# A change to a kernel

A Trainium2 kernel in Tile. Each change is traced through the code before it is run; then its result is given, and at the end why.

## The inputs

From the reference program:

~~~python
D_MODEL = 1024
BATCH = 1
SEQ = 512
DEPTH = 2
D_FF = 4 * D_MODEL
EPS = 1e-6
NEG_BIG = -1e30
M_HEADS = 4
M_DIM = D_MODEL // 16
M_WIDTH = M_HEADS * M_DIM
M_CONV = 4
M_CHUNK = 128
A_HEADS = 4
A_DIM = D_MODEL // 16
A_WIDTH = A_HEADS * 2 * A_DIM
ROT_DIM = A_DIM // 4
ROPE_THETA = 500000.0
Q_BLOCK = 128
H_HEADS = 4
H_DK = D_MODEL // 16
H_DV = D_MODEL // 16
H_WIDTH = H_HEADS * H_DV
H_CHUNK = 64
D_MIX = M_WIDTH + A_WIDTH + H_WIDTH
M_COLS = 4 * M_WIDTH + 2 * M_HEADS
A_COLS = 3 * A_WIDTH
H_COLS = 4 * H_WIDTH
D_IN = M_COLS + A_COLS + H_COLS
kernel_name = 'hymba_style_mlstm_diffattn_hgrn2'
_drawn_inputs = setup_inputs
def setup_inputs(seed: int = 0) -> dict:
    key = jax.random.key(seed)
    ks = jax.random.split(key, 20)
    f32 = jnp.float32
    nrm = lambda k, shp, s: jax.random.normal(k, shp, f32) * s
    f_bias = jnp.broadcast_to(jnp.linspace(3.0, 6.0, M_HEADS, dtype=f32), (DEPTH, M_HEADS))
    mlstm_gate_b = jnp.stack([nrm(ks[4], (DEPTH, M_HEADS), 0.1), f_bias + nrm(ks[5], (DEPTH, M_HEADS), 0.1)], axis=1)
    return {
        'x': jax.random.normal(ks[0], (BATCH, SEQ, D_MODEL), f32),
        'norm1_g': 1.0 + nrm(ks[1], (DEPTH, D_MODEL), 0.02),
        'w_in': nrm(ks[2], (DEPTH, D_MODEL, D_IN), D_MODEL ** -0.5),
        'mlstm_conv_w': nrm(ks[3], (DEPTH, M_CONV, 2 * M_WIDTH), M_CONV ** -0.5),
        'mlstm_gate_b': mlstm_gate_b,
        'mlstm_norm_g': 1.0 + nrm(ks[6], (DEPTH, M_DIM), 0.02),
        'diff_q_norm_g': 1.0 + nrm(ks[7], (DEPTH, A_DIM), 0.02),
        'diff_k_norm_g': 1.0 + nrm(ks[8], (DEPTH, A_DIM), 0.02),
        'diff_lambda': nrm(ks[9], (DEPTH, 4, A_DIM), 0.1),
        'diff_subln_g': 1.0 + nrm(ks[10], (DEPTH, 2 * A_DIM), 0.02),
        'hgrn_lb_param': nrm(ks[11], (DEPTH, H_HEADS * H_DK), 1.0),
        'hgrn_norm_g': 1.0 + nrm(ks[12], (DEPTH, H_DV), 0.02),
        'w_out': nrm(ks[13], (DEPTH, D_MIX, D_MODEL), D_MIX ** -0.5),
        'norm2_g': 1.0 + nrm(ks[14], (DEPTH, D_MODEL), 0.02),
        'w_up': nrm(ks[15], (DEPTH, D_MODEL, D_FF), D_MODEL ** -0.5),
        'w_down': nrm(ks[16], (DEPTH, D_FF, D_MODEL), D_FF ** -0.5),
    }
def setup_inputs(seed=0):
    import zlib
    import numpy as np
    out = dict(_drawn_inputs(seed))
    spreads = {}
    factors = {'mlstm_norm_g': 8.0,
     'diff_q_norm_g': 4.968,
     'diff_k_norm_g': 4.705,
     'diff_subln_g': 4.471,
     'hgrn_lb_param': 3.101,
     'hgrn_norm_g': 8.0}
    for name, (base, spread) in spreads.items():
        noise = np.random.default_rng([zlib.crc32(name.encode()), seed]).standard_normal(out[name].shape)
        drawn = base * np.exp(spread * noise) if base else spread * noise
        out[name] = __import__('jax').numpy.asarray(drawn.astype(out[name].dtype))
    for name, factor in factors.items():
        out[name] = (out[name] * factor).astype(out[name].dtype)
    return out
~~~

## The kernel

This version passes the check below. Parts that the changes do not touch are left out, as marked.

~~~python
import math
from contextlib import ExitStack
import concourse.bass as bass
import concourse.tile as tile
from concourse import mybir
from concourse._compat import with_exitstack
F32 = mybir.dt.float32
F32R = mybir.dt.float32r
U8 = mybir.dt.uint8
AF = mybir.ActivationFunctionType
ALU = mybir.AluOpType
AX = mybir.AxisListType
P = 128
D = 1024
T = 512
NT = T // P
KT = D // P
DEPTH = 2
DFF = 4 * D
EPS = 1e-6
NEG = -1e30
LEVELS = (1, 2, 4, 8, 16, 32, 64)
C_IDENT, C_TRI, C_UM, C_NM, C_BO, C_COS, C_SIN = 0, 128, 256, 384, 896, 898, 930
C_N = 962
S4 = 1024
WP = 1056
WARM = 2
RB = 3
COLS = dict(mq=0, mk=256, mv=512, mo=768, aq=1032, ak=1544, av=2056, hq=2568, hf=2824, hi=3080)
def const_arrays():
    import numpy as np
    c = np.zeros((P, C_N), np.float32)
    r = np.arange(P)
    c[:, C_IDENT:C_IDENT + P] = np.eye(P)
    c[:, C_TRI:C_TRI + P] = r[:, None] <= r[None, :]
    c[:, C_UM:C_UM + P] = np.where(r[:, None] <= r[None, :], 0.0, -NEG)
    c[:, C_NM + 384:C_NM + 512] = np.where(r[None, :] <= r[:, None], 0.0, NEG)
    c[:64, C_BO] = 1.0
    c[64:, C_BO + 1] = 1.0
    half = 8
    inv = (np.float32(500000.0) ** (-np.arange(half, dtype=np.float32) / np.float32(half))).astype(np.float32)
    ang = (np.arange(T, dtype=np.float32)[:, None] * inv[None, :]).astype(np.float32)
    for base, f in ((C_COS, np.cos), (C_SIN, np.sin)):
        tab = f(ang.astype(np.float64)).astype(np.float32).reshape(NT, P, half)
        c[:, base:base + NT * half] = tab.transpose(1, 0, 2).reshape(P, NT * half)
    m = np.zeros((P, len(LEVELS), 64), np.float32)
    for li, n in enumerate(LEVELS):
        blk = np.arange(64) // n
        m[:, li] = ((r[:, None] // n) == 2 * blk[None, :])
    return c, m
@with_exitstack
def hybrid_kernel(ctx, tc, x, norm1_g, w_in, conv_w, gate_b, mlstm_g, qn_g, kn_g, lam_v, subln_g,
                  lb_param, hgrn_g, w_out, norm2_g, w_up, w_down, cst, msk, out):
    nc = tc.nc
    nc.scalar.preload_act_table_set('natural_log_exp_and_others')
    pool = ctx.enter_context(tc.tile_pool(name="main", bufs=1))
    pp = ctx.enter_context(tc.tile_pool(name="ps", bufs=1, space=bass.MemoryType.PSUM))
    uid = [0]
    def sb(shape, tag, dt=F32, bufs=1):
        uid[0] += 1
        return pool.tile(shape, dt, name=f"{tag}_{uid[0]}", tag=tag, bufs=bufs)
    def ps(tag):
        uid[0] += 1
        return pp.tile([P, 512], F32, name=f"p{tag}_{uid[0]}", tag=tag, bufs={"mm": 4, "hx": 1, "ax": 2, "pv": 1}[tag])
    act = nc.scalar.activation
    V = nc.vector
    mm = nc.tensor.matmul
    xs = [pool.tile([P, D], F32, name=f"x{i}", tag=f"x{i}") for i in range(NT)]
    cs = pool.tile([P, C_N], F32, name="cst", tag="cst")
    big = pool.tile([P, 15 * S4], F32, name="big", tag="big")
    def view(v, shape):
        if len(shape) == 1:
            return v
        names = "abcd"[:len(shape)]
        kw = {k: d for k, d in zip(names[1:], shape[1:])}
        return v.rearrange(f"p ({' '.join(names)}) -> p {' '.join(names)}", **kw)
    def slab(a, n, shape=None, off=0):
        return view(big[:, a * S4 + off:a * S4 + off + n], shape or (n,))
    def pair(tag, dt=F32):
        return sb([P, 2 * S4], tag, dt)
    with tc.high_priority():
        nc.sync.dma_start(out=cs[:, 0:P], in_=cst[:, 0:P])
        for a in range(2):
            nc.sync.dma_start(out=xs[0][:, a * 512:(a + 1) * 512], in_=x[0, 0:P, a * 512:(a + 1) * 512])
        warm = slab(14, 512)
        V.memset(warm, 0.0)
        wp = ps("pv")
        for _ in range(WARM):
            mm(wp, warm[:, 0:P], warm, start=True, stop=True)
    def load_x(i):
        nc.sync.dma_start(out=xs[i], in_=x[0, i * P:(i + 1) * P, :])
    mk = pool.tile([P, len(LEVELS), 64], U8, name="msk", tag="msk")
    ident = cs[:, C_IDENT:C_IDENT + P]
# ... lines 94 to 97 left out
    sel = pool.tile([P, 4], F32R, name="sel", tag="sel")
    def bc(ap, n):
        return ap.unsqueeze(len(ap.shape)).broadcast_to(list(ap.shape) + [n])
    def rep(ap, n):
        return ap.unsqueeze(1).broadcast_to([ap.shape[0], n] + list(ap.shape[1:]))
    def flat(t):
        names = "abcd"[:len(t.shape) - 1]
        return t if len(names) == 1 else t.rearrange(f"p {' '.join(names)} -> p ({' '.join(names)})")
    def rsqrt_mean(ss, n, width):
        v = sb([P, width], f"rv{width}", bufs=4 - width // 8)
        y = sb([P, width], f"ry{width}", bufs=4 - width // 8)
        t = sb([P, width], f"rt{width}", bufs=4 - width // 8)
        V.tensor_scalar(v, ss, 1.0 / n, EPS, op0=ALU.mult, op1=ALU.add)
        act(t, v, AF.Ln)
        act(y, t, AF.Exp, scale=-0.5)
        V.tensor_mul(t, y, y)
        V.tensor_mul(t, t, v)
        V.tensor_scalar(t, t, -0.5, 1.5, op0=ALU.mult, op1=ALU.add)
        V.tensor_mul(y, y, t)
        return y
    def sigmoid(dst, src, neg=-1.0):
        act(dst, src, AF.Exp, scale=neg)
        act(dst, dst, AF.Ln, bias=1.0)
        act(dst, dst, AF.Exp, scale=-1.0)
    def load_params(l):
        R = 25
        rows = sb([R, P], "r2", bufs=RB)
        q = nc.sync
        q.dma_start(out=rows[0:16], in_=conv_w[l].rearrange("j (c p) -> (j c) p", p=P))
# ... lines 127 to 137 left out
        def finish():
            pt = ps("hx")
# ... lines 140 to 151 left out
            for w in range(2):
# ... lines 153 to 157 left out
                V.tensor_mul(tb[:, 3], sin, rep(g1, NT))
                tabs.append(tb)
            V.tensor_mul(lv[:, 0], lv[:, 0], lv[:, 1])
            V.tensor_mul(lv[:, 1], lv[:, 2], lv[:, 3])
# ... lines 162 to 166 left out
            V.tensor_scalar(nlam, nlam, -lambda_init, 0.0, op0=ALU.add, op1=ALU.add)
            sm = sb([P, DEPTH, 2], "lbsm", bufs=2)
            lr = pc[:, 21:25].rearrange("p (d c) -> p d c", c=2)
            mx = sb([P, 2], "lbmx")
            V.tensor_max(mx, lr[:, 0], lr[:, 1])
            V.tensor_sub(sm, lr, rep(mx, DEPTH))
            act(sm, sm, AF.Exp)
            V.tensor_add(mx, sm[:, 0], sm[:, 1])
            V.reciprocal(mx, mx)
            V.tensor_mul(sm, sm, rep(mx, DEPTH))
            lb = sb([P, 2, 2], "lb", bufs=2)
            V.tensor_copy(lb[:, 0], sm[:, 0])
            for d in range(1, l + 1):
                V.tensor_add(lb[:, 0], lb[:, 0], sm[:, d])
            V.tensor_sub(lb[:, 0], lb[:, 0], sm[:, 0])
            V.tensor_scalar(lb[:, 1], lb[:, 0], -1.0, 1.0, op0=ALU.mult, op1=ALU.add)
            return dict(pc=pc, tabs=tabs, nlam=nlam, lb=lb, gb=gb)
        return finish
    gcols = {}
    def load_gains(l):
        rows = sb([2 * KT, P], "r2", bufs=RB)
        for a, g in enumerate((norm1_g, norm2_g)):
            nc.scalar.dma_start(out=rows[a * KT:(a + 1) * KT], in_=g[l].rearrange("(k p) -> k p", p=P))
        pt = ps("hx")
        nc.tensor.transpose(pt[:, 0:2 * KT], rows, ident[0:2 * KT, 0:2 * KT])
        gcols[l] = sb([P, 2 * KT], "gcol", bufs=2)
        V.tensor_copy(gcols[l], pt[:, 0:2 * KT])
    def panel(src, n, gain, prio=None, queue=nc.sync):
        w = src.shape[0] // P * n
        raw = sb([P, WP], "wraw", bufs=2)
        hi = sb([P, WP], "whi", F32R, bufs=3)
        lo = sb([P, WP], "wlo", F32R, bufs=3)
        def v3(t):
            return t[:, 0:w].rearrange("p (k n) -> p k n", n=n)
        with tc.high_priority(prio):
            queue.dma_start(out=v3(raw), in_=src.rearrange("(k p) n -> p k n", p=P))
            if gain is None:
                for a in range(0, w, w // 2):
                    ch = slice(a, a + w // 2)
                    nc.scalar.copy(hi[:, ch], raw[:, ch])
                    V.tensor_sub(lo[:, ch], raw[:, ch], hi[:, ch].bitcast(F32))
            else:
                l, c0 = gain
                for k in range(w // n):
                    ch = slice(k * n, (k + 1) * n)
                    g = gcols[l][:, c0 + k:c0 + k + 1]
                    act(hi[:, ch], raw[:, ch], AF.Copy, scale=g)
                    V.scalar_tensor_tensor(lo[:, ch], raw[:, ch], g, hi[:, ch].bitcast(F32),
                                           op0=ALU.mult, op1=ALU.subtract)
        return v3(hi), v3(lo)
    def nat_mm(pt, n, sh, sl, wh, wl, kts, first, last):
        nk = len(kts)
        for j, (a, b) in enumerate(kts):
            mm(pt[:, :n], sh(a), wh[:, b], start=first and j == 0, stop=False)
            mm(pt[:, :n], sh(a), wl[:, b], start=False, stop=False)
            mm(pt[:, :n], sl(a), wh[:, b], start=False, stop=last and j == nk - 1)
    def t_mm(pt, wh, wl, c, hh, hl, tok, first, last):
        col = slice(c * P, (c + 1) * P)
        for k in range(4):
            mm(pt, wh[:, k, col], hh[:, k, tok], start=first and k == 0, stop=False)
            mm(pt, wh[:, k, col], hl[:, k, tok], start=False, stop=False)
            mm(pt, wl[:, k, col], hh[:, k, tok], start=False, stop=last and k == 3)
    def by_tok(t, i):
        return lambda k: t[k // 4][:, k % 4, i * P:(i + 1) * P]
    def by_tile(t, i):
        return lambda k: t[:, i, k]
    def mean_sq(i, ss, scratch, a):
        c = slice(a * 512, a * 512 + 512)
        act(scratch, xs[i][:, c], AF.Square, accum_out=ss[:, a:a + 1])
        if a == 0:
            return None
        v = sb([P, 1], "nv", bufs=4)
        V.tensor_scalar(v, ss[:, 0:1], ss[:, 1:2], 1.0 / D, op0=ALU.add, op1=ALU.mult)
        V.tensor_scalar(v, v, EPS, 0.0, op0=ALU.add, op1=ALU.add)
        return v
    def rsqrt(y, v):
        t = sb([P, 1], "nt", bufs=4)
        act(t, v, AF.Ln)
        act(y, t, AF.Exp, scale=-0.5)
        V.tensor_scalar(t, y, y, v, op0=ALU.mult, op1=ALU.mult)
        V.tensor_scalar(t, t, -0.5, 1.5, op0=ALU.mult, op1=ALU.add)
        V.tensor_mul(y, y, t)
    def split_T(i, hh, hl, a):
        pt = ps("ax")
        for k in range(4):
            nc.tensor.transpose(pt[:, k * P:(k + 1) * P], xs[i][:, (a * 4 + k) * P:(a * 4 + k + 1) * P], ident)
        pv = pt.rearrange("p (k t) -> p k t", k=4)
        dh = hh[a][:, :, i * P:(i + 1) * P]
        nc.scalar.copy(dh, pv)
        V.tensor_sub(hl[a][:, :, i * P:(i + 1) * P], pv, dh.bitcast(F32))
    def hgrn_levels(st):
        q, f, k = st["q"], st["f"], st["k"]
        DG = slab(0, 2 * S4, (2, 8, P))
        yc, yd = st["yc"], st["yd"]
        qts = [view(yc[:, S4:], (2, 512)), view(yd[:, S4:], (2, 512))]
        E, at = {1: f}, 0
        for m in (2, 4, 8, 16, 32, 64, P):
            n = T // m
            E[m] = view(yd[:, at:at + 2 * n], (2, n))
            at += 2 * n
        def half(t, w, m):
            return flat(t).rearrange("p (b w m) -> p b w m", w=2, m=m)[:, :, w]
        def ends(m, w):
            return flat(E[m]).rearrange("p (b w) -> p b w", w=2)[:, :, w]
        def pads(n):
            for g in range(2):
                rw = slice(g * 64, g * 64 + 64)
                nc.scalar.copy(qts[n % 2][rw, g].rearrange("p (b m) -> p b m", m=LEVELS[n]), half(q, 1, LEVELS[n])[rw])
        def first():
            for b in range(2):
                nc.gpsimd.memset(qts[b][64:128, 0], 0.0)
                nc.gpsimd.memset(qts[b][0:64, 1], 0.0)
            qk = slab(7, S4, (2, T))
            V.tensor_mul(qk, q, k)
            V.tensor_mul(q, q, f)
            pads(0)
            dp = ps("hx")
            for p in range(2):
                for j in range(NT):
                    c = (p * 4 + j) * 2
                    mm(dp[:, c:c + 2], qk[:, p, j * P:(j + 1) * P], bones, start=True, stop=True)
            dd = sb([P, 2, 8], "mgt")
            V.tensor_copy(flat(dd), dp[:, 0:16])
# ... lines 290 to 293 left out
        def level(n):
            def go():
                m = LEVELS[n]
                for p in range(2):
                    pt = ps(("hx", "ax")[p])
                    for j in range(NT):
                        mm(pt[:, j * P:(j + 1) * P], k[:, p, j * P:(j + 1) * P],
                           qts[n % 2][:, :, p * 256 + j * 64:p * 256 + (j + 1) * 64], start=True, stop=True)
                    dst = DG[:, p].rearrange("p r (b w m) -> p r b w m", w=2, m=m)[:, :, :, 1]
                    V.copy_predicated(dst, rep(mk[:, n].rearrange("p (b m) -> p b m", m=m), 8),
                                      pt.rearrange("p (r b m) -> p r b m", r=8, m=m))
# ... lines 305 to 309 left out
        kT = [slab(2, 512, (4, P), off=512 * a) for a in range(2)]
        k0, q3 = (slab(3, 2 * P, (2, P), off=2 * P * a) for a in range(2))
        def far():
            for p in range(2):
                V.tensor_scalar(k0[:, p], k[:, p, 0:P], E[P][:, p, 1:2], 0.0, op0=ALU.mult, op1=ALU.add)
                V.tensor_scalar(q3[:, p], q[:, p, 3 * P:], E[P][:, p, 2:3], 0.0, op0=ALU.mult, op1=ALU.add)
            for a in range(2):
                pt = ps(("hx", "ax")[a])
                for p in range(2):
                    tiles = (k[:, p, 0:P], k[:, p, 2 * P:3 * P]) if a == 0 else (k0[:, p], k[:, p, P:2 * P])
                    for i, t in enumerate(tiles):
                        nc.tensor.transpose(pt[:, (2 * p + i) * P:(2 * p + i + 1) * P], t, ident)
                nc.scalar.copy(flat(kT[a]), pt)
        st["blocks"] = DG, kT, q3
        first()
        steps.extend([level(n) for n in range(len(LEVELS))] + [far])
    def hgrn_out(st, mixH):
        DG, (k128, k256), q3 = st["blocks"]
        q, v, sg = st["q"], st["hv"], st["sg"]
        states = slab(4, 768, (6, P))
        nc.gpsimd.memset(states, 0.0)
        for n, base in ((4, 0), (2, 4)):
            pt = ps("hx")
# ... lines 333 to 345 left out
        ss = sb([P, NT, 4], "hss")
        sq = view(st["yd"][:, 0:S4], (NT, 256))
        for j in range(NT):
            po = ps("hx")
# ... lines 350 to 368 left out
    def mlstm_gates(st):
# ... lines 370 to 372 left out
        t1 = sb([P, NT, 4], "mg1")
        t2 = sb([P, NT, 4], "mg2")
# ... lines 375 to 377 left out
        act(t1, t1, AF.Exp, scale=-1.0)
        act(lf, t1, AF.Ln, bias=1.0)
# ... lines 380 to 382 left out
        V.tensor_scalar(t2, fg, 0.0, 0.0, op0=ALU.min, op1=ALU.add)
# ... lines 384 to 388 left out
        fp = ps("hx")
        mm(fp[:, 0:16], tri, flat(lf), start=True, stop=False)
        mm(fp[:, 0:16], tri[:, P - 1:P].broadcast_to([P, P]), flat(pf), start=False, stop=True)
        F = sb([P, NT, 4], "mF")
# ... lines 393 to 395 left out
        tp = ps("hx")
        for j in range(NT):
            nc.tensor.transpose(tp[0:4, j * P:(j + 1) * P], c[:, j], ident)
        rows = [st["yc"][0:4, S4:S4 + T], st["yc"][0:4, S4 + T:]]
# ... lines 400 to 405 left out
        M = rows[cur]
# ... lines 407 to 410 left out
        np_ = ps("hx")
# ... lines 412 to 415 left out
        act(em, em, AF.Exp, scale=-1.0)
# ... lines 417 to 424 left out
        return dict(c=c, M=M2, em=em, we=we)
    def mlstm_conv(st, prm):
        raw, cv = st["raw"], st["cv"]
        w = prm["pc"]
        for c in range(4):
            def wt(j):
                return w[:, j * 4 + c:j * 4 + c + 1]
            V.tensor_scalar(cv[:, c], raw[:, c], wt(3), 0.0, op0=ALU.mult, op1=ALU.add)
# ... lines 433 to 445 left out
    def mlstm(st, gs, mixM, done):
# ... lines 447 to 450 left out
        C = slab(7, 260, (2, 130))
        far = slab(7, 520, (2, 2, 2, 65), off=260)
        nc.gpsimd.memset(C, 0.0)
        pt = ps("ax")
# ... lines 455 to 460 left out
        pt = ps("hx")
# ... lines 462 to 470 left out
            pt = ps("hx")
# ... lines 472 to 475 left out
        off = (0, 256, 384, 640)
        ss = sb([P, NT, 4], "mss")
        for h in range(4):
            g, t = h % 2, h // 2
            mb = ps("ax")
# ... lines 481 to 483 left out
            PT = slab(0, 768, off=768 * (h % 2))
# ... lines 485 to 491 left out
                sp = ps(("hx", "ax")[j % 2])
                mm(sp[:, 0:n], kz[:, g, t, j * P:(j + 1) * P], cv[:, t, j * P:j * P + n], start=True, stop=True)
                V.tensor_mul(PT[:, off[j]:off[j] + n], sp[:, 0:n], PT[:, off[j]:off[j] + n])
            po = ps("pv")
# ... lines 496 to 515 left out
        with tc.high_priority():
            y = rsqrt_mean(flat(ss), 64, 16)
            for i in range(NT):
# ... lines 519 to 521 left out
                done(i)
    def qk_tile(pt, i, r, tab, raw):
        with tc.high_priority():
            act(flat(raw), pt, AF.Copy, scale=r)
# ... lines 526 to 535 left out
        V.tensor_add(x2, t[:, 2], t[:, 3])
    def k_turn(raw, dst, gcol):
        tp = ps("ax")
        rf = flat(raw)
        for h in range(4):
            nc.tensor.transpose(tp[:, h * P:(h + 1) * P], rf[:, h * P:(h + 1) * P], ident)
        act(dst, tp.rearrange("p (h t) -> p h t", h=4), AF.Copy, scale=gcol)
    def attention(st, prm):
        kT, qn, qz, v = st["kT"], st["q_nat"], st["qz"], st["av"]
        tiles = {}
# ... lines 546 to 548 left out
        def q_turn(i, a):
            tp = ps("hx")
            rf = qn[:, i].rearrange("p g d -> p (g d)")
            for h in range(2):
                cols = slice((2 * a + h) * P, (2 * a + h + 1) * P)
                nc.tensor.transpose(tp[:, h * P:(h + 1) * P], rf[:, cols], ident)
            tv = tp[:, 0:2 * P].rearrange("p (h t) -> p h t", h=2)
            for c in range(2):
                rw = slice(c * 64, c * 64 + 64)
                act(qz[rw, a, :, c], tv[rw], AF.Copy, scale=prm["pc"][rw, 18:19])
# ... lines 559 to 561 left out
                tiles[i] = (ps("pv"), sb([P, 4, 2], "als", bufs=2), sb([P, 4, 2], "anm", bufs=2))
# ... lines 563 to 565 left out
                sp = ps("ax")
# ... lines 567 to 580 left out
            tp = ps("ax")
# ... lines 582 to 604 left out
        q_turn(0, 1)
        mixed = None
        for u, unit in enumerate(units):
            if u + 1 < len(units):
                scores(*units[u + 1])
                i, h = units[u + 1]
                if h % 2 and i + 1 < NT:
                    q_turn(i + 1, h // 2)
            turn = values(*unit)
            if mixed:
                mixed()
            mixed = turn
        late.append(mixed)
    def mix_T(src, nb, dh, dl, gcol, tag="hx"):
        tp = ps(tag)
        for b in range(nb):
            nc.tensor.transpose(tp[:, b * P:(b + 1) * P], src[:, b * P:(b + 1) * P], ident)
        tv = tp[:, 0:nb * P].rearrange("p (b t) -> p b t", b=nb)
        act(dh, tv, AF.Copy, scale=gcol)
        V.scalar_tensor_tensor(dl, tv, gcol, dh.bitcast(F32), op0=ALU.mult, op1=ALU.subtract)
    jobs = []
    prms = {}
    layers = []
    late = []
    steps = []
    def add_layer(l):
        S = {}
        layers.append(S)
        tags = [("h0", "h1", "h2", "h3"), ("ya", "yb", "yc", "yd")]
        HT, YT = tags[l % 2], tags[1 - l % 2]
        Y = dict(zip(("ya", "yb", "yc", "yd"), YT))
        def norm1(i, cols):
            if i == 0 and cols.start == 0:
                S["hh"] = [sb([P, 4, T], y, F32R) for y in HT[0:2]]
                S["hl"] = [sb([P, 4, T], y, F32R) for y in HT[2:4]]
                S["ss"] = sb([P, NT, 2], "nss", bufs=2)
                S["r"] = sb([P, NT], "nr", bufs=2)
                S["nr"] = sb([P, NT], "nnr", bufs=2)
            a = cols.start // 512
            with tc.high_priority():
                split_T(i, S["hh"], S["hl"], a)
        def norm1_scale(i, cols):
            a = cols.start // 512
            v = mean_sq(i, S["ss"][:, i], slab(8 + i, 512, off=512 * a), a)
            if a == 1:
                r = S["r"][:, i:i + 1]
                rsqrt(r, v)
                V.tensor_scalar(S["nr"][:, i:i + 1], r, -1.0, 0.0, op0=ALU.mult, op1=ALU.add)
        S["norm1"] = norm1, norm1_scale
        def rows_R():
            S["R"] = sb([P, T], "R")
            pt = ps("hx")
            for i in range(NT):
                mm(pt[:, i * P:(i + 1) * P], S["r"][:, i:i + 1].broadcast_to([P, P]), ident, start=True, stop=True)
            V.tensor_copy(S["R"], pt)
        def start(l=l):
            if l == 0:
                for n, f in enumerate(S["norm1"]):
                    for i in range(NT):
                        for c in range(0, D, 512):
                            if n == 0:
                                f(i, slice(c, c + 512))
                            else:
                                late.append(lambda f=f, i=i, c=c: f(i, slice(c, c + 512)))
            if l == 0:
                prms[0] = prms[0]()
            S["prm"] = prms[l]
            late.append(rows_R)
            for y in ("ya", "yb", "yc", "yd"):
                S[y] = pair(Y[y])
            for n, y, a in (("q", "ya", 0), ("f", "ya", 1), ("k", "yb", 1)):
                S[n] = view(S[y][:, a * S4:(a + 1) * S4], (2, T))
            S["hv"] = slab(5, S4, (NT, 256))
            S["sg"] = slab(6, S4, (NT, 256))
            S["mixH"] = slab(7, S4, (NT, 256))
            S["kT"] = view(pair("kT"), (4, T))
            S["q_nat"] = slab(8, 2 * S4, (NT, 8, 64))
            S["kz"] = slab(8, 2 * S4, (2, 2, T))
            S["qz"] = view(S["ya"][:, S4:2 * S4], (2, 2, 2, P))
            S["av"] = slab(10, 2 * S4, (4, T))
            S["raw"] = slab(0, 2 * S4, (4, T))
            S["cv"] = slab(3, 2 * S4, (4, T))
            S["osig"] = view(S["yc"][:, 0:S4], (NT, 256))
            S["mixM"] = slab(6, S4, (NT, 256))
            S["vx"] = view(S["yd"][:, 0:1040], (NT, 4, 65))
        def mix_operands(name, tags, nk):
            if len(tags) == 1:
                t = pair(tags[0], F32R)
                S[name] = [view(t[:, a * S4:(a + 1) * S4], (NT, nk, P)) for a in (0, 1)]
            else:
                S[name] = [view(pair(t, F32R), (NT, nk, P)) for t in tags]
        def nat_group(c0, n, evac, first=None, after=None):
            pts = {}
            npan = KT * n // 1024 if n == 512 else 2
            kk = KT // npan
            for a in range(npan):
                def go(w, a=a):
                    if a == 0 and first:
                        first()
                    for i in range(NT):
                        if a == 0:
                            pts[i] = ps("mm")
                        nat_mm(pts[i], n, by_tok(S["hh"], i), by_tok(S["hl"], i), *w,
                               [(a * kk + k, k) for k in range(kk)], a == 0, a == npan - 1)
                        if a == npan - 1:
                            evac(pts[i], i)
                    if a == npan - 1 and after:
                        after()
                jobs.append((w_in[l, a * kk * P:(a + 1) * kk * P, c0:c0 + n], n, (l, a * kk), go))
        def t_group(w, g0, c0, hs, evac, halves=1, after=None):
            pts = {}
            for a in range(2):
                def go(wt, a=a):
                    hh, hl = hs()
                    for th in range(halves):
                        tok = slice(th * T // halves, (th + 1) * T // halves)
                        for c in range(2):
                            if a == 0:
                                pts[c, th] = ps("mm")
                            pt = pts[c, th][:, 0:T // halves]
                            t_mm(pt, *wt, c, hh[a], hl[a], tok, a == 0, a == 1)
                            if a == 1:
                                evac(pt, c, tok)
                    if a == 1 and after:
                        after()
                jobs.append((w[l, a * 512:(a + 1) * 512, c0:c0 + 256], 256, (l, g0 + 4 * a), go))
        def t_panel(c0, evac, after=None):
            t_group(w_in, 0, c0, lambda: (S["hh"], S["hl"]), evac, 1, after)
        def ev_hihg(pt, i):
            with tc.high_priority():
                r = S["r"][:, i:i + 1]
                act(S["hv"][:, i], pt[:, 0:256], AF.Copy, scale=r)
                sigmoid(S["sg"][:, i], pt[:, 256:512], S["nr"][:, i:i + 1])
                V.scalar_tensor_tensor(S["sg"][:, i], pt[:, 256:512], r, S["sg"][:, i], op0=ALU.mult, op1=ALU.mult)
        def ev_hq(pt, c, _):
            if l == 0 and c == 0:
                V.tensor_add(sel, ident[:, 0:4], ident[:, 32:36])
                mf = slab(13, len(LEVELS) * 64, (len(LEVELS), 64))
                nc.sync.dma_start(out=mf, in_=msk)
                V.tensor_copy(mk, mf)
            with tc.high_priority():
                V.tensor_mul(pt, pt, S["R"])
                sigmoid(S["q"][:, c], pt)
                V.tensor_mul(S["q"][:, c], S["q"][:, c], pt)
        def ev_hf(pt, c, _):
            lb = S["prm"]["lb"]
            with tc.high_priority():
                V.tensor_mul(pt, pt, S["R"])
                sigmoid(S["f"][:, c], pt)
                sigmoid(S["k"][:, c], pt, 1.0)
                V.tensor_scalar(S["f"][:, c], S["f"][:, c], lb[:, 1, c:c + 1], lb[:, 0, c:c + 1], op0=ALU.mult, op1=ALU.add)
                V.tensor_scalar(S["k"][:, c], S["k"][:, c], lb[:, 1, c:c + 1], 0.0, op0=ALU.mult, op1=ALU.add)
        def first_mo():
            S["gt"] = sb([P, NT, 8], "mgt")
        def ev_mo(pt, i):
            with tc.high_priority():
                V.scalar_tensor_tensor(S["gt"][:, i], pt[:, 256:264], S["r"][:, i:i + 1], S["prm"]["gb"],
                                       op0=ALU.mult, op1=ALU.add)
                sigmoid(S["osig"][:, i], pt[:, 0:256], S["nr"][:, i:i + 1])
            if i == NT - 1:
                S["gs"] = mlstm_gates(S)
        def ev_mv(pt, i):
            with tc.high_priority():
                act(S["vx"][:, i, :, 0:64], pt[:, 0:256].rearrange("p (h d) -> p h d", d=64), AF.Copy,
                    scale=S["r"][:, i:i + 1])
            if i == NT - 1:
                nc.gpsimd.memset(S["vx"][:, :, :, 64:65], 1.0)
                pc = S["prm"]["pc"]
                mix_operands("mM", ("kT",), 2)
                mlstm(S, S["gs"], S["mixM"],
                      lambda t: mix_T(S["mixM"][:, t], 2, S["mM"][0][:, t], S["mM"][1][:, t], pc[:, 16:17], ("hx", "ax")[t % 2]))
        def mix_H():
            mix_operands("mH", (YT[0],), 2)
            for t in range(NT):
                mix_T(S["mixH"][:, t], 2, S["mH"][0][:, t], S["mH"][1][:, t], S["prm"]["pc"][:, 17:18])
        def ev_mqk(base):
            def f(pt, c, _):
                with tc.high_priority():
                    V.tensor_mul(S["raw"][:, base + c], pt, S["R"])
            return f
        def ev_ak(pt, i):
            raw = sb([P, 8, 64], "r2", bufs=RB)
            qk_tile(pt, i, S["r"][:, i:i + 1], S["prm"]["tabs"][1], raw)
            late.append(lambda: k_turn(raw, S["kT"][:, :, i * P:(i + 1) * P], S["prm"]["pc"][:, 19:20]))
        def ev_aq(pt, i):
            qk_tile(pt, i, S["r"][:, i:i + 1], S["prm"]["tabs"][0], S["q_nat"][:, i])
            if i == NT - 1:
                mix_operands("mA", (YT[1], "mA"), 4)
                attention(S, S["prm"])
        def ev_av(pt, i):
            with tc.high_priority():
                act(S["av"][:, i], pt, AF.Copy, scale=S["r"][:, i:i + 1])
# ... lines 797 to 805 left out
        nat_group(COLS["mv"], 256, ev_mv)
        def nat_rows(w, r0, st, done):
            held = []
            def go(wt):
                held.append(wt)
                if len(held) < 2:
                    return
                for i in range(NT):
                    hi, lo = st(i)
                    for hf in range(2):
                        cols = slice(hf * 512, hf * 512 + 512)
                        pt = ps("mm")
                        nat_mm(pt, 512, hi, lo, *held[hf], [(0, 0), (1, 1)], True, True)
                        with tc.high_priority():
                            V.tensor_add(xs[i][:, cols], xs[i][:, cols], pt)
                        done(i, cols)
            for c0 in (0, 512):
                jobs.append((w[l, r0:r0 + 256, c0:c0 + 512], 512, None, go))
        def nat_pair(w, r0, nk, st, n, add, done):
            kk = 1024 // n
            for c0 in range(0, D, n):
                pts = {}
                for a in range(0, nk, kk):
                    def go(wt, a=a, c0=c0, pts=pts):
                        for i in range(NT):
                            hi, lo = st(i)
                            for hf in range(n // 512):
                                cw = slice(hf * 512, hf * 512 + 512)
                                if a == 0:
                                    pts[i, hf] = ps("mm")
                                nat_mm(pts[i, hf], 512, hi, lo, wt[0][:, :, cw], wt[1][:, :, cw],
                                       [(a + k, k) for k in range(kk)], a == 0, a + kk == nk)
                                if a + kk == nk:
                                    cols = slice(c0 + hf * 512, c0 + hf * 512 + 512)
                                    with tc.high_priority():
                                        add(i, cols, pts[i, hf])
                                    done(i, cols)
                    jobs.append((w[l, r0 + a * P:r0 + (a + kk) * P, c0:c0 + n], n, None, go))
        def add_rows(i, cols, pt):
            V.tensor_add(xs[i][:, cols], xs[i][:, cols], pt)
        def add_scaled(i, cols, pt):
            V.scalar_tensor_tensor(xs[i][:, cols], pt, S["r2"][:, i:i + 1], xs[i][:, cols], op0=ALU.mult, op1=ALU.add)
        def norm2(i, cols):
            if i == 0 and cols.start == 0:
                ys = [view(pair(y, F32R), (4, T)) for y in YT]
                S["h2"] = ys[0:2], ys[2:4]
                S["ss"] = sb([P, NT, 2], "nss", bufs=2)
                S["r2"] = sb([P, NT], "nr", bufs=2)
            a = cols.start // 512
            with tc.high_priority():
                split_T(i, *S["h2"], a)
            v = mean_sq(i, S["ss"][:, i], slab(8 + i, 512, off=512 * a), a)
            if a == 1:
                V.reciprocal(S["r2"][:, i:i + 1], v)
        def none(i, cols):
            pass
        def st_of(name):
            return lambda i: (by_tile(S[name][0], i), by_tile(S[name][1], i))
        nat_pair(w_out, 768, 2, st_of("mH"), 512, add_rows, none)
        nat_pair(w_out, 256, 4, st_of("mA"), 512, add_rows, none)
        nat_rows(w_out, 0, st_of("mM"), norm2)
        NG = DFF // 512
        def up_group(g):
            def ev(base):
                def f(pt, c, tok):
                    if g == 4 and base + c == 0 and l + 1 < DEPTH:
                        load_gains(l + 1)
                        prms[l + 1] = load_params(l + 1)()
                    if g == 0 and base + c == 0 and tok.start == 0:
                        S["ah"] = [sb([P, 4, T], y, F32R) for y in HT[0:2]]
                        S["al"] = [sb([P, 4, T], y, F32R) for y in HT[2:4]]
                    r = slab(0, T, off=T * c)[:, tok]
                    q = slab(1, T, off=T * c)[:, tok]
                    ah, al = S["ah"][g % 2][:, base + c, tok], S["al"][g % 2][:, base + c, tok]
                    act(r, pt, AF.Relu)
                    V.tensor_mul(q, r, r)
                    nc.scalar.copy(ah, q)
                    V.tensor_sub(al, q, ah.bitcast(F32))
                return f
            for a in range(2):
                t_group(w_up, KT, g * 512 + a * 256, lambda: S["h2"], ev(2 * a), 2 if g == 0 else 1)
        def down_group(g):
            def st(i):
                return tuple((lambda k, t=t[g % 2]: t[:, k, i * P:(i + 1) * P]) for t in (S["ah"], S["al"]))
            def done(i, cols):
                if g < NG - 1:
                    return
                if l + 1 < DEPTH:
                    for f in layers[l + 1]["norm1"]:
                        f(i, cols)
                else:
                    nc.sync.dma_start(out=out[0, i * P:(i + 1) * P, cols], in_=xs[i][:, cols])
            nat_pair(w_down, g * 512, 4, st, 512, add_scaled, done)
        up_group(0)
        for g in range(NG):
            if g + 1 < NG:
                up_group(g + 1)
            down_group(g)
    for l in range(DEPTH):
        add_layer(l)
    AHEAD = 2
    pend = []
    load_gains(0)
    for n in range(AHEAD):
        pend.append(panel(*jobs[n][:3], 0, (nc.scalar, nc.sync)[n]))
        load_x(n + 1)
    load_x(3)
    prms[0] = load_params(0)
    nc.sync.dma_start(out=cs[:, P:], in_=cst[:, P:])
    for n, job in enumerate(jobs):
        if n + AHEAD < len(jobs):
            pend.append(panel(*jobs[n + AHEAD][:3]))
        due = len(late)
        job[3](pend.pop(0))
        for f in late[:due]:
            f()
        del late[:due]
        if steps:
            steps.pop(0)()
_INS = ['x', 'norm1_g', 'w_in', 'mlstm_conv_w', 'mlstm_gate_b', 'mlstm_norm_g', 'diff_q_norm_g', 'diff_k_norm_g',
        'diff_lambda', 'diff_subln_g', 'hgrn_lb_param', 'hgrn_norm_g', 'w_out', 'norm2_g', 'w_up', 'w_down']
_OUTS = [((1, 512, 1024), 'float32')]
def kernel(**inputs):
    import numpy as _np
    import concourse.bacc as _bacc
    import concourse.tile as _tile
    from concourse import mybir as _mybir
    from concourse.bass_utils import run_bass_kernel_spmd as _run
    nc = _bacc.Bacc("TRN2", target_bir_lowering=False, num_devices=1)
    arrays, args = {}, []
    full = {n: inputs[n] for n in _INS}
    full['cst'], full['msk'] = const_arrays()
    for name, val in full.items():
        a = _np.ascontiguousarray(val)
        arrays[f"in_{name}_dram"] = a
        args.append(nc.dram_tensor(f"in_{name}_dram", a.shape, _mybir.dt.from_np(a.dtype), kind="ExternalInput").ap())
    for i, (shape, dtype) in enumerate(_OUTS):
        dt = _mybir.dt.from_np(_np.dtype(dtype))
        args.append(nc.dram_tensor(f"out_{i}_dram", shape, dt, kind="ExternalOutput").ap())
    with _tile.TileContext(nc) as tc:
        hybrid_kernel(tc, *args)
    r = _run(nc, [arrays], core_ids=[0])
    got = tuple(r.results[0][f"out_{i}_dram"] for i in range(len(_OUTS)))
    return got[0]
~~~

## The check

Each version is built for the chip and then run in the instruction-level simulator with its race detector on. The run must end, and the outputs must be finite and agree with the reference within bounds. A version can fail by a data race, a semaphore race, a deadlock, NaN or inf, wrong values, a read of memory that it has not written, or a refusal by the build. The simulator fills memory that was never written with NaN and refuses most reads of bytes that still belong to an earlier tile. Tile gives a tile its slot at its first write; tiles of one tag take their slots in the order in which the code first writes them, while other ready work may be reordered; a deadlock over slots is found when the kernel is built.

## Change 1, to the kernel above

~~~diff
--- before.py
+++ after.py
@@ -25,6 +25,7 @@
 S4 = 1024
 WP = 1056
 WARM = 2
+ORDER = ("duduuduuduu", "uuduudududu", "uuuduuduudd")
 RB = 3
 COLS = dict(mq=0, mk=256, mv=512, mo=768, aq=1032, ak=1544, av=2056, hq=2568, hf=2824, hi=3080)
 def const_arrays():
@@ -67,7 +68,8 @@
     mm = nc.tensor.matmul
     xs = [pool.tile([P, D], F32, name=f"x{i}", tag=f"x{i}") for i in range(NT)]
     cs = pool.tile([P, C_N], F32, name="cst", tag="cst")
-    big = pool.tile([P, 15 * S4], F32, name="big", tag="big")
+    big = pool.tile([P, 9 * S4], F32, name="big", tag="big")
+    mid = []
     def view(v, shape):
         if len(shape) == 1:
             return v
@@ -75,7 +77,10 @@
         kw = {k: d for k, d in zip(names[1:], shape[1:])}
         return v.rearrange(f"p ({' '.join(names)}) -> p {' '.join(names)}", **kw)
     def slab(a, n, shape=None, off=0):
-        return view(big[:, a * S4 + off:a * S4 + off + n], shape or (n,))
+        area, a = (mid[-1], a - 7) if 7 <= a < 13 else (big, a - 6 if a >= 13 else a)
+        return view(area[:, a * S4 + off:a * S4 + off + n], shape or (n,))
+    def middle(dt=F32):
+        return sb([P, 6 * S4], "mid", dt)
     def pair(tag, dt=F32):
         return sb([P, 2 * S4], tag, dt)
     with tc.high_priority():
@@ -191,6 +196,25 @@
         nc.tensor.transpose(pt[:, 0:2 * KT], rows, ident[0:2 * KT, 0:2 * KT])
         gcols[l] = sb([P, 2 * KT], "gcol", bufs=2)
         V.tensor_copy(gcols[l], pt[:, 0:2 * KT])
+    def halves(hi, lo, raw, w):
+        for a in range(0, w, w // 2):
+            ch = slice(a, a + w // 2)
+            nc.scalar.copy(hi[:, ch], raw[:, ch])
+            V.tensor_sub(lo[:, ch], raw[:, ch], hi[:, ch].bitcast(F32))
+    def block_panel(raw, fresh, add):
+        hi = sb([P, WP], "whi", F32R, bufs=3)
+        lo = sb([P, WP], "wlo", F32R, bufs=3)
+        def v3(t):
+            return t[:, 0:S4].rearrange("p (k n) -> p k n", n=256)
+        def rows(b):
+            return b.rearrange("(k p) n -> p k n", p=P)
+        with tc.high_priority():
+            if fresh is not None:
+                nc.sync.dma_start(out=v3(raw), in_=rows(fresh))
+            for b in add:
+                nc.gpsimd.dma_start(out=v3(raw), in_=rows(b), accum_op=ALU.add)
+            halves(hi, lo, raw, S4)
+        return v3(hi), v3(lo)
     def panel(src, n, gain, prio=None, queue=nc.sync):
         w = src.shape[0] // P * n
         raw = sb([P, WP], "wraw", bufs=2)
@@ -201,10 +225,7 @@
         with tc.high_priority(prio):
             queue.dma_start(out=v3(raw), in_=src.rearrange("(k p) n -> p k n", p=P))
             if gain is None:
-                for a in range(0, w, w // 2):
-                    ch = slice(a, a + w // 2)
-                    nc.scalar.copy(hi[:, ch], raw[:, ch])
-                    V.tensor_sub(lo[:, ch], raw[:, ch], hi[:, ch].bitcast(F32))
+                halves(hi, lo, raw, w)
             else:
                 l, c0 = gain
                 for k in range(w // n):
@@ -246,7 +267,7 @@
         V.tensor_scalar(t, y, y, v, op0=ALU.mult, op1=ALU.mult)
         V.tensor_scalar(t, t, -0.5, 1.5, op0=ALU.mult, op1=ALU.add)
         V.tensor_mul(y, y, t)
-    def split_T(i, hh, hl, a):
+    def split_T(i, hh, hl, a, z=None):
         pt = ps("ax")
         for k in range(4):
             nc.tensor.transpose(pt[:, k * P:(k + 1) * P], xs[i][:, (a * 4 + k) * P:(a * 4 + k + 1) * P], ident)
@@ -254,6 +275,8 @@
         dh = hh[a][:, :, i * P:(i + 1) * P]
         nc.scalar.copy(dh, pv)
         V.tensor_sub(hl[a][:, :, i * P:(i + 1) * P], pv, dh.bitcast(F32))
+        if z is not None:
+            nc.scalar.copy(z[:, a * 4:(a + 1) * 4, i * P:(i + 1) * P], pv)
     def hgrn_levels(st):
         q, f, k = st["q"], st["f"], st["k"]
         DG = slab(0, 2 * S4, (2, 8, P))
@@ -645,7 +668,7 @@
                 split_T(i, S["hh"], S["hl"], a)
         def norm1_scale(i, cols):
             a = cols.start // 512
-            v = mean_sq(i, S["ss"][:, i], slab(8 + i, 512, off=512 * a), a)
+            v = mean_sq(i, S["ss"][:, i], slab(13, 512, off=512 * a), a)
             if a == 1:
                 r = S["r"][:, i:i + 1]
                 rsqrt(r, v)
@@ -672,6 +695,7 @@
             late.append(rows_R)
             for y in ("ya", "yb", "yc", "yd"):
                 S[y] = pair(Y[y])
+            mid.append(middle())
             for n, y, a in (("q", "ya", 0), ("f", "ya", 1), ("k", "yb", 1)):
                 S[n] = view(S[y][:, a * S4:(a + 1) * S4], (2, T))
             S["hv"] = slab(5, S4, (NT, 256))
@@ -849,14 +873,56 @@
             if i == 0 and cols.start == 0:
                 ys = [view(pair(y, F32R), (4, T)) for y in YT]
                 S["h2"] = ys[0:2], ys[2:4]
+                S["z"] = slab(2, 4 * S4, (KT, T))
                 S["ss"] = sb([P, NT, 2], "nss", bufs=2)
                 S["r2"] = sb([P, NT], "nr", bufs=2)
+                S["r"] = sb([P, NT], "nnr", bufs=2)
             a = cols.start // 512
             with tc.high_priority():
-                split_T(i, *S["h2"], a)
-            v = mean_sq(i, S["ss"][:, i], slab(8 + i, 512, off=512 * a), a)
+                split_T(i, *S["h2"], a, S["z"])
+            v = mean_sq(i, S["ss"][:, i], slab(13, 512, off=512 * a), a)
             if a == 1:
                 V.reciprocal(S["r2"][:, i:i + 1], v)
+                rsqrt(S["r"][:, i:i + 1], v)
+                if i == NT - 1:
+                    steps.extend(blocks())
+        def blocks():
+            z = S["z"]
+            b11, b12 = z[:, 0:4, 0:256], z[:, 0:4, 256:]
+            b21, b22 = z[:, 4:8, 0:256], z[:, 4:8, 256:]
+            x = slab(6, S4, (4, 256))
+            F = S["F"] = {}
+            def put(name, src, place):
+                if place == 4:
+                    S["mid"] = middle(F32R)
+                t = pair(YT[place], F32R) if place < 4 else S["mid"][:, (place - 4) * 2 * S4:(place - 3) * 2 * S4]
+                hi, lo = (view(t[:, a * S4:(a + 1) * S4], (4, 256)) for a in (0, 1))
+                for k in (0, 2):
+                    nc.scalar.copy(hi[:, k:k + 2], src[:, k:k + 2])
+                    V.tensor_sub(lo[:, k:k + 2], src[:, k:k + 2], hi[:, k:k + 2].bitcast(F32))
+                F[name] = hi, lo
+            def scale(k0):
+                if k0 == 0:
+                    rows_R()
+                for k in range(k0, k0 + 4):
+                    V.scalar_tensor_tensor(z[:, k], z[:, k], gcols[l][:, KT + k:KT + k + 1], S["R"],
+                                           op0=ALU.mult, op1=ALU.mult)
+            def s2():
+                put("b11", b11, 4)
+                V.tensor_sub(x, b11, b12)
+            def s3():
+                put("t1", x, 5)
+                V.tensor_sub(b12, b12, b22)
+            def s5():
+                put("t3", b12, 1)
+            def s6():
+                V.tensor_add(x, x, b22)
+                put("t2", x, 6)
+            def s8():
+                V.tensor_sub(x, b21, x)
+                put("t4", x, 2)
+            return [lambda: scale(0), lambda: scale(4), s2, s3, lambda: put("b21", b21, 0), s5, s6, s8,
+                    lambda: put("b22", b22, 3)]
         def none(i, cols):
             pass
         def st_of(name):
@@ -865,25 +931,88 @@
         nat_pair(w_out, 256, 4, st_of("mA"), 512, add_rows, none)
         nat_rows(w_out, 0, st_of("mM"), norm2)
         NG = DFF // 512
-        def up_group(g):
+        def relu2(src, r, q, ah, al):
+            act(r, src, AF.Relu)
+            act(q, r, AF.Square)
+            nc.scalar.copy(ah, q)
+            V.tensor_sub(al, q, ah.bitcast(F32))
+        def up_first():
             def ev(base):
                 def f(pt, c, tok):
-                    if g == 4 and base + c == 0 and l + 1 < DEPTH:
-                        load_gains(l + 1)
-                        prms[l + 1] = load_params(l + 1)()
-                    if g == 0 and base + c == 0 and tok.start == 0:
+                    if base + c == 0 and tok.start == 0:
                         S["ah"] = [sb([P, 4, T], y, F32R) for y in HT[0:2]]
                         S["al"] = [sb([P, 4, T], y, F32R) for y in HT[2:4]]
-                    r = slab(0, T, off=T * c)[:, tok]
-                    q = slab(1, T, off=T * c)[:, tok]
-                    ah, al = S["ah"][g % 2][:, base + c, tok], S["al"][g % 2][:, base + c, tok]
-                    act(r, pt, AF.Relu)
-                    V.tensor_mul(q, r, r)
-                    nc.scalar.copy(ah, q)
-                    V.tensor_sub(al, q, ah.bitcast(F32))
+                    relu2(pt, slab(0, T, off=T * c)[:, tok], slab(1, T, off=T * c)[:, tok],
+                          S["ah"][0][:, base + c, tok], S["al"][0][:, base + c, tok])
                 return f
             for a in range(2):
-                t_group(w_up, KT, g * 512 + a * 256, lambda: S["h2"], ev(2 * a), 2 if g == 0 else 1)
+                t_group(w_up, KT, a * 256, lambda: S["h2"], ev(2 * a), 2)
+        def up_group(g):
+            c0 = g * 512
+            w = {(i, j): w_up[l, (j - 1) * 512:j * 512, c0 + (i - 1) * 256:c0 + i * 256]
+                 for i in (1, 2) for j in (1, 2)}
+            st = {}
+            tmp = [slab(13, 512), slab(13, 512, off=512), slab(14, 512)]
+            def raw(tag):
+                if g == 1:
+                    S["raw_" + tag] = pair(tag)
+                return S["raw_" + tag][:, g % 2 * S4:(g % 2 + 1) * S4]
+            def in_ring():
+                return sb([P, WP], "wraw", bufs=2)
+            def product(wt, name, bank, tag=None):
+                if tag:
+                    st[bank] = ps(tag)
+                pt = st[bank]
+                wh, wl = wt
+                hh, hl = S["F"][name]
+                for c in range(2):
+                    col = slice(c * P, (c + 1) * P)
+                    dst = pt[:, c * 256:(c + 1) * 256]
+                    for k in range(4):
+                        mm(dst, wh[:, k, col], hh[:, k], start=bool(tag) and c == 0 and k == 0, stop=False)
+                        mm(dst, wh[:, k, col], hl[:, k], start=False, stop=False)
+                        mm(dst, wl[:, k, col], hh[:, k], start=False, stop=c == 1 and k == 3)
+            def put(src, i, j):
+                n = 2 * i + j
+                tok = slice(j * 256, (j + 1) * 256)
+                def two(v):
+                    return v.rearrange("p (c t) -> p c t", c=2)
+                relu2(two(src), two(slab(0, 512, off=512 * (n % 2))), two(slab(1, 512, off=512 * (n % 2))),
+                      S["ah"][g % 2][:, 2 * i:2 * i + 2, tok], S["al"][g % 2][:, 2 * i:2 * i + 2, tok])
+            def p1(wt):
+                product(wt, "b11", "A", "hx")
+                nc.scalar.copy(tmp[0], st["A"])
+            def p5(wt):
+                product(wt, "t1", "D", "ax")
+            def p2(wt):
+                product(wt, "b21", "A")
+                put(st["A"], 0, 0)
+            def p7(wt):
+                product(wt, "t3", "C", "ax")
+            def p6(wt):
+                product(wt, "t2", "B", "pv")
+                if g == 4 and l + 1 < DEPTH:
+                    load_gains(l + 1)
+                    prms[l + 1] = load_params(l + 1)()
+                V.tensor_sub(tmp[1], st["B"], tmp[0])
+                V.tensor_add(tmp[2], st["C"], tmp[1])
+                V.tensor_sub(tmp[2], tmp[2], st["D"])
+                put(tmp[2], 1, 1)
+            def p4(wt):
+                product(wt, "t4", "C")
+                V.tensor_add(tmp[0], st["C"], tmp[1])
+                put(tmp[0], 1, 0)
+            def p3(wt):
+                product(wt, "b22", "D")
+                V.tensor_sub(tmp[1], st["D"], tmp[1])
+                put(tmp[1], 0, 1)
+            return [((lambda: block_panel(raw("mA"), w[1, 1], [])), p1),
+                    ((lambda: block_panel(raw("kT"), w[2, 1], [w[2, 2]])), p5),
+                    ((lambda: block_panel(in_ring(), w[1, 2], [])), p2),
+                    ((lambda: block_panel(raw("mA"), None, [w[2, 1]])), p7),
+                    ((lambda: block_panel(raw("kT"), None, [w[1, 1]])), p6),
+                    ((lambda: block_panel(in_ring(), w[2, 2], [])), p4),
+                    ((lambda: block_panel(raw("kT"), None, [w[1, 2]])), p3)]
         def down_group(g):
             def st(i):
                 return tuple((lambda k, t=t[g % 2]: t[:, k, i * P:(i + 1) * P]) for t in (S["ah"], S["al"]))
@@ -895,12 +1024,17 @@
                         f(i, cols)
                 else:
                     nc.sync.dma_start(out=out[0, i * P:(i + 1) * P, cols], in_=xs[i][:, cols])
-            nat_pair(w_down, g * 512, 4, st, 512, add_scaled, done)
-        up_group(0)
+            nat_pair(w_down, g * 512, 4, st, 512, add_rows if g else add_scaled, done)
+        up_first()
         for g in range(NG):
+            n = len(jobs)
+            down_group(g)
             if g + 1 < NG:
-                up_group(g + 1)
-            down_group(g)
+                down = jobs[n:]
+                del jobs[n:]
+                up = [(prep, None, None, go) for prep, go in up_group(g + 1)]
+                for s in ORDER[min(g, 1) if g + 2 < NG else 2]:
+                    jobs.append((up if s == "u" else down).pop(0))
     for l in range(DEPTH):
         add_layer(l)
     AHEAD = 2
@@ -914,7 +1048,8 @@
     nc.sync.dma_start(out=cs[:, P:], in_=cst[:, P:])
     for n, job in enumerate(jobs):
         if n + AHEAD < len(jobs):
-            pend.append(panel(*jobs[n + AHEAD][:3]))
+            src, w, gain, _ = jobs[n + AHEAD]
+            pend.append(src() if callable(src) else panel(src, w, gain))
         due = len(late)
         job[3](pend.pop(0))
         for f in late[:due]:
~~~

### Trace

1. Hunks in order:
- `ORDER`: three interleaving strings.
- `big` 15 to 9 slabs; `slab` sends 7..12 to `mid[-1]`, 13 and 14 to `big` 7 and 8; `middle` is tag "mid", 6*S4.
- `halves` factored out; `block_panel`: optional fresh DMA, GpSimd accumulating DMAs into `raw`, tags whi/wlo.
- `split_T`: extra copy of the "ax" bank into `z`.
- `mean_sq` scratch moves to slab 13; `start` allocates `mid`.
- `norm2`: `z` in slabs 2..5, a new `S["r"]` (tag nnr), queues `blocks`.
- `blocks`: operands b11, t1, t2 in "mid"; b21, t3, t4, b22 in YT[0..3].
- `up_first`, seven-product `up_group` (banks hx, ax, ax, pv; tags mA, kT, wraw); `add_rows` for g ≥ 1; job interleave; callable prefetch.

2. Space. `big` loses 6*1024*4 = 24576 bytes per partition and "mid" adds 24576 at `bufs=1`. Tags mA and kT keep the size of `pair`. The SBUF total does not move, and no PSUM tag is added.

3. Slab map. Does a printed slab cross a cut? `sg` and `mixM` fill slab 6 only. `C`, `far`, `qk` and `mixH` sit in 7, `q_nat` in 8..9, `av` in 10..11, `mf` and `warm` in `big` 7 and 8. None crosses 6/7 or 12/13. Slab uses inside attention and mlstm are partly left out. `mid.append(middle())` precedes the first `slab(7, ...)` of `start`, and the norm1 scratch needs no `mid`.

4. Job counts. `nat_pair` with n = 512, nk = 4 gives kk = 2 and 2*2 = 4 down jobs; `up_group` returns 7. Each string holds 4 d and 7 u. g = 0 takes string 0, g = 1..5 string 1, g = 6 string 2, g = 7 has no up jobs. Both lists empty exactly.

5. Is each `F[name]` set before its product? One step pops after every job. `scale(0)` follows the second `nat_rows` job. The four `up_first` jobs are followed by `scale(4)`, `s2` (b11), `s3` (t1) and b21. In string 0: d then t3; p1 (b11) then t2; d then t4; p5 (t1) then b22; p2 (b21). Then p7, p6, p4 and p3 find t3, t2, t4 and b22. b21 takes YT[0] after the fourth `up_first` job, when every reader of `h2` is traced, so that slot frees.

6. Algebra as intended, with A = `w[i, j]` and B = blocks of `z`; t1 = B11−B12, t3 = B12−B22, t2 = t1+B22, t4 = B21−t2.
- C11 = A11·B11 + A12·B21.
- `tmp[1]` = P6−P1 = (A21+A22)·t2 − A11·t3.
- Adding P7 = (A11+A21)·t3 gives A21·B11 + A22·t2.
- Subtracting P5 = (A21+A22)·t1 from that gives A21·B12 + A22·B22 = C22.
- Adding P4 = A22·t4 instead gives C21.
- P5 + P3 − `tmp[1]` = A11·B12 + A12·B22 = C12.

All four hold, provided `raw("mA")` still holds A11 at p7 and `raw("kT")` holds the running sum at p6 and p3.

7. Scaling. Group 0 keeps the gained panel and `add_scaled` with `r2` = 1/v. Groups 1..7 use `z` times gain times `R`, rebuilt by `rows_R()` from the new `S["r"]`, so the square already carries 1/v and `add_rows` is right. All four columns of `S["r"]` are written by `rsqrt` before `scale(0)`.

8. Does the raw tile survive between calls? The lines:
`if g == 1: S["raw_" + tag] = pair(tag)` and `return S["raw_" + tag][:, g % 2 * S4:(g % 2 + 1) * S4]`.
`raw` is called inside each lambda, and the condition tests only `g`. `pair` calls `sb`, which makes a new tile with a new `uid` on every call. Calls for g = 1, in prefetch order, all on columns 1024..2047:
- p1: `raw("mA")`, tile M1, fresh DMA of `w[1, 1]`.
- p5: `raw("kT")`, tile K1, fresh `w[2, 1]`, then accumulate `w[2, 2]`.
- p7: `raw("mA")`, a new tile M2, `fresh` is `None`.
- p6: `raw("kT")`, a new tile K2, `fresh` is `None`.
- p3: a new tile K3, `fresh` is `None`.

The first access to M2 is `nc.gpsimd.dma_start(out=v3(raw), in_=rows(b), accum_op=ALU.add)`. The Trainium skill, DMA: Bandwidth & Descriptors, states that an accumulating DMA reads its destination and writes it afterwards. No line writes M2 before that. With `bufs=1` M2 receives M1's slot once `halves` has read M1, so the 4096 bytes per partition being read are A11 written under M1's name. The check refuses most reads of bytes that belong to an earlier tile. This occurs in layer 0, group 1, on every schedule, and repeats for K2 and K3.

9. Groups 2..7. The branch is skipped, so M2 and K3 persist. g = 2 uses columns 0..1023, g = 3 and g = 7 columns 1024..2047, each opened by a fresh DMA at p1 and p5. These trips are sound; the fault is confined to g = 1 of each layer.

10. Do the slots of step 8 block the build? M1 waits on the `mA` operand, last read in the `w_out` jobs; K1 waits on `mM`, last read in `nat_rows`. M2, K2 and K3 each wait on `halves` of the predecessor, traced earlier. `middle(F32R)` at `s2` follows the mixers. The next layer's `hh`/`hl` take the YT tags in down group 7, after p3 of group 7. No cycle forms on printed lines.

11. PSUM. `start=bool(tag) and c == 0 and k == 0` clears the bank's bits once. The Trainium skill, PSUM — Partial Sum Buffer, says such a start clears the whole bank and a later matmul without it overwrites where bits are clear, so columns 256..511 open correctly. The stop flag and engine reads leave bits set, so p2, p4 and p3 add onto P1, P7 and P5. "hx" is held from p1 to p2, and `load_gains` asks for it in p6, after `put(st["A"], 0, 0)`. D and C fill both "ax" slots until p3 and p4; `split_T` next wants "ax" only in group 7. Other lines of `finish` are left out. Down jobs keep the four "mm" banks to themselves.

12. Operands. Each vector op in p6, p4 and p3 has one PSUM input at most. The accumulating DMA is issued from GpSimd with an fp32 SBUF destination, and the adds to one tile are separate DMAs on overlapping bytes that Tile orders. `ah[(g+1) % 2]` is written while down group g reads `ah[g % 2]`; its earlier readers, down group g−1, are traced before.

13. Weighing. Counts, algebra, banks and slots close on printed lines. The open fault is step 8: the accumulating DMA for p7 in group 1 reads a tile that nothing has written under its own name. It is certain on every schedule and comes before any output is stored. Should the simulator count that DMA only as a write, the physical bytes would be the wanted A11 and the result could come out right, or NaN could appear; both rank lower. The forecast is a refused read of an earlier tile's data.

Verdict before the run: it reads memory that it has not written, or goes out of bounds (chance of passing: 14 in 100).

### Result

The version read memory that it had not written, or went out of bounds.

~~~text
RuntimeError: Attempt to read data for sbuf tensor mA_540_3562 (id: 332) accessed memory that's potentially conflicting with
  - mA_515_3324 (line 62, id: 313)
~~~

## Trying a fix

Step 8 found this fault: tile `mA_540_3562` is its M2 for p7 and `mA_515_3324` is M1. The repair keeps one tile per tag and layer; the condition inside `raw` mends the kT calls of p6 and p3 too.

~~~diff
--- before.py
+++ after.py
@@ -955,5 +955,5 @@
             tmp = [slab(13, 512), slab(13, 512, off=512), slab(14, 512)]
             def raw(tag):
-                if g == 1:
+                if "raw_" + tag not in S:
                     S["raw_" + tag] = pair(tag)
                 return S["raw_" + tag][:, g % 2 * S4:(g % 2 + 1) * S4]
~~~

`S` is new for each layer, so p1 and p5 of group 1 make the two tiles and every later call finds them, with A11 and the running sums under their own names. Both tiles are now held until group 7 ends, but the next layer asks for mA and kT only after that. The remaining risk is a hidden second fault, in left-out lines of `finish` that may want a held bank, or in precision; it is moderate. Chance of passing: 82 in 100.

The patched version stopped with an error in the simulator.

~~~text
RuntimeError: I-3569: start=False matmul into phx_530_3451 outside an open accumulation group in that PSUM bank (none started, already stopped, or the data belongs to another group): missing start=True?
~~~

### A second try, on top of the first

The first fault is gone: the run passes that DMA, and one it hid now shows. The message says I-3569 is a `start=False` matmul into `phx_530_3451` outside an open group. That tile is bank A, opened in p1. There `product` ends with `stop=c == 1 and k == 3`; then p2 calls `product(wt, "b21", "A")` without a tag, so `start=bool(tag) and ...` is false on a stopped group. p4 on C and p3 on D repeat it. A repair can make every product a group of its own, rather than leave groups open while engines read them. That rests on no rule about such reads. The sums then move to SBUF: p2 adds P1 from `tmp[0]`; p6 saves W = P7 + P6 − P1 and P5 − (P6 − P1) for p4 and p3.

~~~diff
--- before.py
+++ after.py
@@ -970,5 +970,5 @@
                     dst = pt[:, c * 256:(c + 1) * 256]
                     for k in range(4):
-                        mm(dst, wh[:, k, col], hh[:, k], start=bool(tag) and c == 0 and k == 0, stop=False)
+                        mm(dst, wh[:, k, col], hh[:, k], start=c == 0 and k == 0, stop=False)
                         mm(dst, wh[:, k, col], hl[:, k], start=False, stop=False)
                         mm(dst, wl[:, k, col], hh[:, k], start=False, stop=c == 1 and k == 3)
@@ -987,5 +987,6 @@
             def p2(wt):
                 product(wt, "b21", "A")
-                put(st["A"], 0, 0)
+                V.tensor_add(tmp[2], st["A"], tmp[0])
+                put(tmp[2], 0, 0)
             def p7(wt):
                 product(wt, "t3", "C", "ax")
@@ -996,14 +997,15 @@
                     prms[l + 1] = load_params(l + 1)()
                 V.tensor_sub(tmp[1], st["B"], tmp[0])
-                V.tensor_add(tmp[2], st["C"], tmp[1])
-                V.tensor_sub(tmp[2], tmp[2], st["D"])
+                V.tensor_add(tmp[0], st["C"], tmp[1])
+                V.tensor_sub(tmp[2], tmp[0], st["D"])
                 put(tmp[2], 1, 1)
+                V.tensor_sub(tmp[1], st["D"], tmp[1])
             def p4(wt):
                 product(wt, "t4", "C")
-                V.tensor_add(tmp[0], st["C"], tmp[1])
+                V.tensor_add(tmp[0], st["C"], tmp[0])
                 put(tmp[0], 1, 0)
             def p3(wt):
                 product(wt, "b22", "D")
-                V.tensor_sub(tmp[1], st["D"], tmp[1])
+                V.tensor_add(tmp[1], st["D"], tmp[1])
                 put(tmp[1], 0, 1)
             return [((lambda: block_panel(raw("mA"), w[1, 1], [])), p1),
~~~

Each product now opens its bank with a start at columns 0 to 255 and closes it, as p1 already ran, and P7 and P5 are read before p4 and p3 overwrite them. C21 = W + P4, C22 = W − P5 and C12 = P3 + P5 − (P6 − P1), so the algebra holds; no tile or bank is added. Each vector op has one PSUM input. What remains is a fault in group 1's later products or beyond, or rounding against the bounds. Chance of passing: 84 in 100.

The patched version passed the check.

The run bears out both mends: one raw tile per tag and layer, and a closed accumulation group per product. It passed in the simulator; the patched version was not run on a chip. It removes both faults that the check reported; as said below, a chip would likely have met neither. What it gives up is adding P2, P4 and P3 onto their banks in PSUM; p2 and p6 each gain one vector op.

## Why change 1 failed

The check's rule decides the first fault: most reads of bytes that still belong to an earlier tile are refused, and the accumulating DMA counts as such a read. Before the change `panel` made and filled `raw` in one call.

With `bufs=1` both tiles take one slot, handed over after `halves` reads it, so a chip would likely add onto `w[1, 1]` as intended and only the checker objects (not run).

The second fault has a rule of its own, given by the second message: in the simulator, a matmul with `start=False` issued as in `product` here needs an accumulation group still open in its bank, and the stop there ends that group. Step 11 reasoned from the written-bits alone. Before the change, `t_mm` and `nat_mm` set stop only on a group's last matmul, and neither added to a group after its stop. The Trainium skill, PSUM — Partial Sum Buffer, says that setting `last_mm` has no observable effect on hardware, so a chip would likely have added P2 onto P1 here (not run).

The trace in hindsight. The forecast was right on the first fault, and step 8 decided it: `raw` is called inside each lambda, and M2's first access is the accumulating DMA. The result settles step 13's doubt, since the simulator counts that DMA as a read, and step 10's, since the build found no slot cycle. The repeat on K2 and K3 was not reached. Step 11 let p2, p4 and p3 add onto stopped groups; what it says of the bits describes the chip, but the simulator also follows the group and refused p2, so step 13 was wrong that the banks close. Step 3 rested partly on left-out slab uses, step 5 on `steps` being empty after left-out jobs, step 11 on left-out lines of `finish`.

To carry over. When a change builds a sum in SBUF through accumulating DMAs issued from separate deferred calls, count how often the helper returning the destination allocates. The fresh load and every accumulation must name the same tile object, since sharing a tag and slot does not make the bytes readable. For a sum built in PSUM across such calls, check as well that no stop comes before the last product.
